# A change to a kernel

A Trainium2 kernel in raw Bass. Each change is traced through the code before it is run; then its result is given, and at the end why.

## The inputs

From the reference program:

~~~python
D_MODEL = 1024
BATCH = 1
SEQ = 512
DEPTH = 2
DEC_BATCH = 1
DEC_SEQ = 32
PAST_LEN = 512
CHUNK = 64
Q_BLOCK = 128
D_FF = 2816
N_SUB = 3
MLA_HEADS = 8
MLA_NOPE = 64
MLA_ROPE = 32
MLA_V = 64
Q_RANK = 256
KV_RANK = 128
MLA_IN = Q_RANK + KV_RANK + MLA_ROPE
RET_HEADS = 8
RET_DK = 64
RET_DV = 64
RET_IN = 2 * RET_HEADS * RET_DK + 2 * RET_HEADS * RET_DV
D_IN = MLA_IN + RET_IN
D_MIX = MLA_HEADS * MLA_V + RET_HEADS * RET_DV
ROPE_BASE = 10000.0
EPS = 1e-6
MLA_SCALE = (MLA_NOPE + MLA_ROPE) ** -0.5
RET_SCALE = RET_DK ** -0.5
NEG_INF = -1e30
kernel_name = "hybrid_mla_retention_streaming_step"
_drawn_inputs = setup_inputs
def setup_inputs(seed: int = 0) -> dict:
    key = jax.random.key(seed)
    ks = jax.random.split(key, 24)
    f32 = jnp.float32
    nrm = lambda k, shape, scale: jax.random.normal(k, shape, f32) * scale
    return {
        'x_prompt': nrm(ks[0], (BATCH, SEQ, D_MODEL), 1.0),
        'x_sample': nrm(ks[1], (DEC_BATCH, DEC_SEQ, D_MODEL), 1.0),
        'cache_kv_latent': nrm(ks[2], (DEPTH, DEC_BATCH, PAST_LEN, KV_RANK), 1.0),
        'cache_k_rope': nrm(ks[3], (DEPTH, DEC_BATCH, PAST_LEN, MLA_ROPE), 1.0),
        'state_ret': nrm(ks[4], (DEPTH, DEC_BATCH, RET_HEADS, RET_DK, RET_DV), 0.5),
        'c_prompt': nrm(ks[5], (BATCH, D_MODEL), 1.0),
        'c_sample': nrm(ks[6], (DEC_BATCH, D_MODEL), 1.0),
        'ada_w': nrm(ks[7], (DEPTH, D_MODEL, 3 * N_SUB * D_MODEL), 0.3 * D_MODEL ** -0.5),
        'ada_b': nrm(ks[8], (DEPTH, 3 * N_SUB * D_MODEL), 0.02),
        'norm_pre': 1.0 + nrm(ks[9], (DEPTH, N_SUB, D_MODEL), 0.05),
        'norm_post': 1.0 + nrm(ks[10], (DEPTH, N_SUB, D_MODEL), 0.05),
        'ffn_w1': nrm(ks[11], (DEPTH, 2, D_MODEL, D_FF), D_MODEL ** -0.5),
        'ffn_w3': nrm(ks[12], (DEPTH, 2, D_MODEL, D_FF), D_MODEL ** -0.5),
        'ffn_w2': nrm(ks[13], (DEPTH, 2, D_FF, D_MODEL), D_FF ** -0.5),
        'w_in': nrm(ks[14], (DEPTH, D_MODEL, D_IN), D_MODEL ** -0.5),
        'q_norm': 1.0 + nrm(ks[15], (DEPTH, Q_RANK), 0.05),
        'kv_norm': 1.0 + nrm(ks[16], (DEPTH, KV_RANK), 0.05),
        'w_uq': nrm(ks[17], (DEPTH, Q_RANK, MLA_HEADS * (MLA_NOPE + MLA_ROPE)), Q_RANK ** -0.5),
        'w_uk': nrm(ks[18], (DEPTH, KV_RANK, MLA_HEADS * MLA_NOPE), KV_RANK ** -0.5),
        'w_uv': nrm(ks[19], (DEPTH, KV_RANK, MLA_HEADS * MLA_V), KV_RANK ** -0.5),
        'w_out': nrm(ks[20], (DEPTH, D_MIX, D_MODEL), D_MIX ** -0.5),
    }
def setup_inputs(seed=0):
    import zlib
    import numpy as np
    out = dict(_drawn_inputs(seed))
    spreads = {}
    factors = {'cache_k_rope': 3.931, 'norm_post': 3.379, 'q_norm': 8.0}
    for name, (base, spread) in spreads.items():
        noise = np.random.default_rng([zlib.crc32(name.encode()), seed]).standard_normal(out[name].shape)
        drawn = base * np.exp(spread * noise) if base else spread * noise
        out[name] = __import__('jax').numpy.asarray(drawn.astype(out[name].dtype))
    for name, factor in factors.items():
        out[name] = (out[name] * factor).astype(out[name].dtype)
    return out
~~~

## The kernel

This version passes the check below. Parts that the changes do not touch are left out, as marked.

~~~python
from contextlib import ExitStack
import numpy as np
import concourse.bass as bass
from concourse import mybir
F32 = mybir.dt.float32
F32R = mybir.dt.float32r
BF16 = mybir.dt.bfloat16
ALU = mybir.AluOpType
ACT = mybir.ActivationFunctionType
AX = mybir.AxisListType
P = 128
D = 1024
DEPTH = 2
NP_, NS = 512, 32
T = NP_ + NS
# ... lines 16 to 20 left out
KD = D // P
FT = D_FF // P
# ... lines 23 to 31 left out
UP_C = 2 * FT
# ... lines 33 to 42 left out
CH = UP_C + DN_C + MIX_C + UP_C + DN_C
FFN_C = (0, UP_C + DN_C + MIX_C)
MIX_C0 = UP_C + DN_C
assert CH % 2 == 0 and UP_C % 4 == 0 and DN_C % 4 == 0 and MIX_C % 4 == 0
MODS = 9 * KD
ADA_RING = 4
ADA_A = 48
ADA_B = 24
COL_A = 2 * ADA_A // ADA_RING + 8
COL_B = 2 * ADA_B // ADA_RING + 4
N_CONST = 9
# ... lines 54 to 66 left out
    def __init__(self, sem, per_layer, before=0):
        self.sem, self.per_layer, self.before = sem, per_layer, before
    def at(self, layer, n):
        return layer * self.per_layer + (self.before + n)
def streaming_trunk(nc, a, o):
    ctx = ExitStack()
    with ctx:
        def sb(name, shape, dt=F32):
            return ctx.enter_context(nc.sbuf_tensor(name, shape, dt))
# ... lines 76 to 90 left out
                            total += int(np.prod(shape[1:])) * 4
                    size = max(size, total)
            return made, size
        def signal(name, per_layer, before=0):
# ... lines 95 to 100 stand in the diff
        wide_s = sb("wide_s", [P, 2, TW])
        wide_v = sb("wide_v", [P, 2, TW])
        tmp_s, tmp_v = wide_s[:, :, 0:T], wide_v[:, :, 0:T]
        root = sb("root", [P, T])
        wide_rinv = sb("wide_rinv", [P, TW])
        rinv = wide_rinv[:, 0:T]
        squares = sb("squares", [P, T])
        ones = sb("ones", [P, P])
        mods = sb("mods", [P, 2, MODS])
        mul_pre = sb("mul_pre", [P, 3, 2, KD])
        mul_post = sb("mul_post", [P, 3, 2, KD])
        row_max, neg_max, exp_sum, inv_sum = (sb(n, [P, 8]) for n in ("row_max", "neg_max", "exp_sum", "inv_sum"))
        acc = sb("acc", [P, 2, ADA_RING])
        gains = sb("gains", [P, 3])
        junk = [tmp_v[:, v, :].bitcast(BF16)[:, 0:D] for v in range(2)]
        ident = sb("ident", [P, P])
        half_ones = sb("half_ones", [P, P])
        k_decay = sb("k_decay", [P, 4, 4, 2])
        k_decays = sb("k_decays", [NS, HEADS])
        cross = sb("cross", [P, 4, 2, NS])
        own_head = sb("own_head", [P, 4, NS])
        state_decay = sb("state_decay", [P, 4])
        ada_b = sb("ada_b", [P, DEPTH * MODS + 16])
        g_pre = sb("g_pre", [P, DEPTH * 3 * KD + KD])
        g_post = sb("g_post", [P, DEPTH * 3 * KD])
        g_lat = sb("g_lat", [P, DEPTH * 3])
        eps = sb("eps", [P, 1])
        eps_root = sb("eps_root", [P, 1])
        tok_root = sb("tok_root", [P, TOK])
        tok_inv = sb("tok_inv", [P, TOK])
        neg_row = sb("neg_row", [P, 64])
        scratch = sb("scratch", [P, 24])
        hm, size = overlay([
            [("h_hi", [P, KD, TW], F32R), ("h_lo", [P, KD, TW], F32R)],
            [("ada_w", [P, ADA_RING, D], F32), ("ada_end", [P, KD * TW - ADA_RING * D], F32),
# ... lines 136 to 142 left out
        sb("h_space", [P, size // 4])
        h_hi, h_lo, o_ffn, ada_w = hm["h_hi"], hm["h_lo"], hm["o_ffn"], hm["ada_w"]
        decay, mla_hi, mla_lo, ret_hi, ret_lo = hm["decay"], hm["mla_hi"], hm["mla_lo"], hm["ret_hi"], hm["ret_lo"]
        um, size = overlay([
            [("u_hi", [P, FT, T], F32R), ("u_lo", [P, FT, T], F32R)],
            [("kv", [P, T], F32), ("kpe", [P, T], F32), ("q_nope", [P, 4, T], F32), ("q_pe", [P, 2, T], F32),
             ("ret_v", [P, 4, T], F32), ("ret_g", [P, 4, T], F32), ("kv_tok", [P, P], F32),
             ("w_ukv", [P, 8, P], F32), ("state_in", [P, 4, VD], F32), ("state_p", [P, 4, VD], F32),
             [[("z_tmp", [P, 2, TW], F32)], [("k_n", [P, 4, 512], F32)]],
             [[("kpe_swap", [P, T], F32), ("q_pe_swap", [P, 2, T], F32), ("rope_tab", [P, 4, T], F32)],
              [("ret_st1", [P, 2, TRI], F32), ("v_first", [P, 2, 512], F32)]],
             [[("ret_q", [P, 4, T], F32), ("ret_k", [P, 4, T], F32),
               [[("zq", [P, 2, T], F32), ("qn_hi", [P, 2, T], F32R), ("qn_lo", [P, 2, T], F32R)],
                [("v_tok", [P, 5, 512], F32)]]],
              [("prob", [P, 2, 2, 512], F32), ("pt", [P, 2, 2, 512], F32),
# ... lines 158 to 163 stand in the diff
        ret_v, ret_g, kv_tok, w_ukv, ret_q, ret_k = (
            um[n] for n in ("ret_v", "ret_g", "kv_tok", "w_ukv", "ret_q", "ret_k"))
        kpe_swap, q_pe_swap, rope_tab, v_tok, state_in, zq = (
# ... lines 167 to 173 stand in the diff
        v_mla = [um["v_first"][:, 0, :], um["v_first"][:, 1, :], squares[:, 0:512], root[:, 0:512]]
        o_lats, cache_kv, cache_pe, cache_tok, o_mix = (
            um[n] for n in ("o_lats", "cache_kv", "cache_pe", "cache_tok", "o_mix"))
        ps = ctx.enter_context(nc.psum_tensor("ps", [P, 8, 512], F32))
# ... lines 178 to 186 left out
            return ps[:, bank:bank + 2, :].rearrange("p b n -> p (b n)")[:, 0:T]
        def c_psum(v):
            return ps[:, 4 + 2 * v:6 + 2 * v, :].rearrange("p b n -> p (b n)")
        landed = [signal(f"landed{i}", 16 * CH // 2) for i in range(2)]
# ... lines 191 to 199 stand in the diff
        x_sq = signal("x_sq", 24)
        sums = signal("sums", 3 * SUMS, 2)
        sq_added = signal("sq_added", 3 * SQ, 2)
        rooted = signal("rooted", 6)
        inverted = signal("inverted", 6)
        inv_spread = signal("inv_spread", 3)
        h_high = signal("h_high", 54)
        h_ready = signal("h_ready", 54)
        H_AT = (0, 18, 36)
# ... lines 209 to 273 left out
        cache_new = signal("cache_new", 4)
        stored = signal("stored", 16 * 4)
        const_first = signal("const_first", 0)
        const_in = signal("const_in", 0)
# ... lines 278 to 283 stand in the diff
        @block.sync
        def _(sp):
            def load_ada(tile, slot):
                sp.dma_start(ada_w[:, slot, :], a["ada"][bass.ds(tile, 1)].rearrange("a p n -> p (a n)"))\
                    .then_inc(ada_landed[slot].sem, 16)
            def load_chunk(l, c, slot, src, width):
                sp.wait_ge(lo_done.sem, lo_done.at(l, c - 1))
# ... lines 291 to 307 stand in the diff
            for t, n in consts:
# ... lines 309 to 315 stand in the diff
                ahead = 3 if s == 0 else 0
                def load_dn(i, k):
                    load_chunk(l, base + UP_C + i * 4 + k, k % 2,
                               a["w_dn"][bass.ds((l * 2 + s) * DN_C + i * 4 + k, 1)], DN_T * P)
                def ada_tile(i, t):
                    sp.wait_ge(ada_done.sem, ada_done.at(l, 2 * first + 2 * per * i + 2 * (t - ADA_RING + 1)))
                    load_ada(l * MODS + 16 + first + i * per + t, t % ADA_RING)
                def down(i, ada=True):
                    for k in range(4):
                        load_dn(i, k)
                        for t in range(k * per // 4, (k + 1) * per // 4) if ada else ():
                            ada_tile(i, t - ahead)
                load_dn(0, 0)
                load_dn(0, 1)
                sp.wait_ge(w_used.sem, w_used.at(l, base + UP_C))
                for t in range(ADA_RING):
                    load_ada(l * MODS + 16 + first + t, t)
                load_dn(0, 2)
                load_dn(0, 3)
                for t in range(ADA_RING, per - ahead):
                    ada_tile(0, t)
                with sp.Fori(1, 4 - s) as i:
# ... lines 338 to 340 left out
                for t in range(per - ahead, per) if s == 0 else ():
                    ada_tile(3, t)
            for l in range(DEPTH):
                ffn(l, 0)
                for c in range(MIX_C):
                    load_chunk(l, MIX_C0 + c, c % 2, a["w_mix"][bass.ds(l * MIX_C + c, 1)], KD * P)
                    if c == 1:
                        sp.wait_ge(w_used.sem, w_used.at(l, MIX_C0))
                        sp.dma_start(rope_tab[:, :, :], a["rope"]).then_inc(tables.sem, 16)
                        sp.dma_start(state_in[:, :, :], a["state"][bass.ds(l, 1)].rearrange("a p i v -> p (a i) v"))\
                            .then_inc(tables.sem, 16)
                    if c == Z_C + 1:
                        sp.wait_ge(w_used.sem, w_used.at(l, MIX_C0 + Z_C))
                        sp.dma_start(w_ukn[:, :, :], a["ukn"][bass.ds(l, 1)].rearrange("a r n -> r (a n)"))\
                            .then_inc(ukn_in.sem, 16)
                    if c == Z_C + UQ_C:
                        sp.dma_start(decay[:, :, :], a["decay"]).then_inc(decay_in.sem, 16)
                    if c == OUT_C0 + 1:
                        sp.wait_ge(kv_ready.sem, kv_ready.at(l, 1))
                        sp.dma_start(o["kv"][bass.ds(l, 1)].rearrange("a p n -> p (a n)"), kv[:, :]).then_inc(stored.sem, 16)
                        sp.wait_ge(rope.sem, rope.at(l, 3))
                        sp.dma_start(o["kpe"][bass.ds(l, 1)].rearrange("a p n -> p (a n)"), kpe[0:ROPE, :]).then_inc(stored.sem, 16)
                        sp.wait_ge(st_ev.sem, st_ev.at(l, 16))
                        sp.dma_start(o["state_p"][bass.ds(l, 1)].rearrange("a p i v -> p (a i) v"), state_p[:, :, :])\
                            .then_inc(stored.sem, 16)
                        sp.dma_start(o["state_s"][bass.ds(l, 1)].rearrange("a p i v -> p (a i) v"), state_in[:, :, :])\
                            .then_inc(stored.sem, 16)
                        sp.wait_ge(ro_mm.sem, ro_mm.at(l, 4))
                        sp.dma_start(cache_kv[:, 0:PAST], a["cache_kv"][bass.ds(l, 1)].rearrange("a p n -> p (a n)"))\
                            .then_inc(caches.sem, 16)
                        sp.dma_start(cache_pe[:, 0:PAST], a["cache_pe"][bass.ds(l, 1)].rearrange("a p n -> p (a n)"))\
                            .then_inc(caches.sem, 16)
                        sp.dma_start(cache_tok[:, :, :], a["cache_tok"][bass.ds(l, 1)].rearrange("a p b r -> p (a b) r"))\
                            .then_inc(caches.sem, 16)
                ffn(l, 1)
            for m in range(KD):
                sp.wait_ge(x_new[m % 2].sem, x_new[m % 2].at(DEPTH - 1, 2 * (KD // 2) + m // 2 + 1))
                sp.dma_start(o["y"][:, m, :], x[:, m, :]).then_inc(y_out.sem, 16)
            sp.wait_ge(y_out.sem, 16 * KD)
            sp.wait_ge(stored.sem, stored.at(DEPTH, 0))
        @block.gpsimd
        def _(pool):
# ... lines 383 to 389 left out
            def add_square(l, j, m, buf):
                pool.wait_ge(out_sq.sem, out_sq.at(l, j * KD + m + 1))
                pool.wait_ge(sq_added.sem, sq_added.at(l, j * SQ + N_EARLY + m))
                pool.tensor_tensor(squares[:, :], squares[:, :], tmp_s[:, buf, :], ALU.add).then_inc(sq_added.sem, 1)
            def add_first_squares(l, j):
                pool.wait_ge(out_sq.sem, out_sq.at(l, j * KD + 2))
                pool.tensor_tensor(squares[:, :], tmp_s[:, 0, :], tmp_s[:, 1, :], ALU.add).then_inc(sq_added.sem, 2)
            def add_x_squares(l, j, m):
                pool.wait_ge(x_sq.sem, x_sq.at(l, j * KD + m + 1))
                if m == 1:
                    pool.tensor_tensor(squares[:, :], tmp_s[:, 0, :], tmp_s[:, 1, :], ALU.add).then_inc(sq_added.sem, 2)
                else:
                    pool.wait_ge(sq_added.sem, sq_added.at(l, j * SQ + m))
                    pool.tensor_tensor(squares[:, :], squares[:, :], tmp_s[:, m % 2, :], ALU.add)\
                        .then_inc(sq_added.sem, 1)
            def add_odd(l, j, m):
                pool.wait_ge(x_prod.sem, x_prod.at(l, j * KD + m + 1))
                pool.tensor_tensor(x[:, m, :], x[:, m, :], tmp_v[:, 1, :], ALU.add).then_inc(x_new[1].sem, 1)
# ... lines 408 to 417 left out
            def ffn(l, s):
                turn_over(l, 2 * s, FFN_C[s])
                with pool.Fori(2, UP_C // 2) as i:
                    for k in range(2):
                        low(l, FFN_C[s] + i * 2 + k, k, KD * P)
                for i in range(3):
                    for k in range(2):
                        low(l, FFN_C[s] + UP_C + i * 2 + k, k, DN_T * P)
                add_first_squares(l, 2 * s)
                with pool.Fori(0, 2) as i:
                    for m in range(2):
                        for k in range(2):
                            low(l, FFN_C[s] + UP_C + i * 4 + 2 * (m + 3) + k, k, DN_T * P)
                        add_square(l, 2 * s, i * 2 + m + 2, m)
                for k in range(2):
                    low(l, FFN_C[s] + UP_C + 2 * (KD - 1) + k, k, DN_T * P)
                add_square(l, 2 * s, KD - 2, 0)
            for l in range(DEPTH):
                ffn(l, 0)
                turn_over(l, 1, MIX_C0)
                with pool.Fori(2, (OUT_C0 + 2) // 2) as i:
# ... lines 439 to 451 left out
                    if m < KD - 2:
                        low(l, MIX_C0 + OUT_C0 + m + 2, m % 2, KD * P)
                    add_square(l, 1, m, m % 2)
# ... lines 455 to 466 stand in the diff
                for t in range(2):
                    n = slice(t * half, (t + 1) * half)
                    pe.matmul(ps[:, bank + t, 0:half], wh, hi[:, n], start=start, stop=False)
# ... lines 470 to 484 left out
            def spread(l, n, bank):
                pe.wait_ge(inverted.sem, inverted.at(l, 2 * n + 2))
                for b in range(4):
                    pe.transpose(ps[:, bank, b * P:(b + 1) * P], tok_inv[:, b:b + 1].to_broadcast([P, P]), ident[:, :])
                pe.transpose(ps[:, bank + 1, 0:NS], tok_inv[P - NS:P, 4:5].to_broadcast([NS, P]),
# ... lines 490 to 496 stand in the diff
                        for t in range(2):
                            n = slice(t * HW, (t + 1) * HW)
                            pe.matmul(ps[:, 2 * w + t, 0:HW], w_hi[:, w, k * P:(k + 1) * P], h_hi[:, k, n],
                                      start=k == 0, stop=False)
                            pe.matmul(ps[:, 2 * w + t, 0:HW], w_lo[:, w, k * P:(k + 1) * P], h_hi[:, k, n],
                                      start=False, stop=False)
                for w in range(2):
                    for k in range(KD):
                        if w == 0:
                            pe.wait_ge(h_ready.sem, h_ready.at(l, H_AT[j] + 2 + 2 * k + 2))
# ... lines 507 to 523 left out
            def up(l, s):
                base = FFN_C[s]
                def feature(i, f, w):
                    pe.wait_ge(lo_done.sem, lo_done.at(l, base + i * 4 + 2 * f + w + 1))
                    for k in range(KD):
                        last = tile3(4 * f + 2 * w, w, k, h_hi[:, k, :], h_lo[:, k, :], k == 0, k == KD - 1, HW)
# ... lines 530 to 535 left out
                with pe.Fori(1, FT // 2) as i:
# ... lines 537 to 540 left out
            def out_tiles(l, j, chunk0, per_tile, chunk_tiles, operand, ready):
# ... lines 542 to 558 left out
                with pe.Fori(1, KD // 2) as i:
# ... lines 560 to 562 left out
                if j != 1:
                    pe.wait_ge(ada_done.sem, ada_done.at(l, 2 * (ADA_A if j == 0 else ADA_A + ADA_B)))
# ... lines 565 to 568 left out
            def ffn(l, s):
# ... lines 570 to 573 left out
                out_tiles(l, 2 * s, FFN_C[s] + UP_C, 2, DN_T, lambda k: (u_hi[:, k, :], u_lo[:, k, :]), ready)
            def mixer(l):
                def z_tile(z, bank, slot, evacuated=None):
                    if evacuated is not None:
                        pe.wait_ge(z_mul.sem, z_mul.at(l, evacuated))
                    pe.wait_ge(lo_done.sem, lo_done.at(l, MIX_C0 + z + 1))
                    for k in range(KD):
                        last = tile3(bank, slot, k, h_hi[:, k, :], h_lo[:, k, :], k == 0, k == KD - 1, HW)
# ... lines 582 to 827 left out
                        pe.wait_ge(at_ev.sem, at_ev.at(l, NU))
                    if k >= 4:
                        pe.wait_ge(mla_low.sem, mla_low.at(l, 5))
# ... lines 831 to 836 stand in the diff
                ffn(l, 1)
        @block.scalar
        def _(act):
            def used(l, c):
                act.wait_ge(w_used.sem, w_used.at(l, c + 1))
            def high(l, c, slot, width):
                act.wait_ge(w_used.sem, w_used.at(l, c - 1))
                act.wait_ge(landed[slot].sem, landed[slot].at(l, 16 * (c // 2) + 16))
                nc.scalar.copy(w_hi[:, slot, 0:width], raw[:, slot, 0:width]).then_inc(hi_done.sem, 1)
            def high_at(l, base, i2, k, width):
# ... lines 847 to 849 left out
                nc.scalar.copy(w_hi[:, k, 0:width], raw[:, k, 0:width]).then_inc(hi_done.sem, 1)
            def root_of(l, sig, n, bank, count):
                nc.scalar.activation(halves(root[:, :]), pair(bank), ACT.Sqrt, bias=eps[:, 0:1],
                                     scale=1.0 / count).then_inc(sig.sem, 1)
            def token_root(l, n, bank):
# ... lines 855 to 867 stand in the diff
                        nc.scalar.activation(h_hi[:, m, n], x[:, m, n], ACT.Copy,
                                             scale=mul_pre[:, j, v, m:m + 1]).then_inc(h_high.sem, 1)
                def squared(m):
                    if m < 2:
                        act.wait_ge(sums.sem, sums.at(l, j * SUMS))
                    elif m < N_EARLY + 2:
                        act.wait_ge(sq_added.sem, sq_added.at(l, j * SQ + max(2, m - 1)))
# ... lines 875 to 886 stand in the diff
                root_of(l, rooted, 2 * j, 6, D)
                high(l, next_chunk + 3, 1, KD * P)
            def up(l, s):
                base = FFN_C[s]
                def tile(i, f, last_width, ahead=True):
                    n = s * FT + i * 2 + f
                    for k in range(2) if ahead else ():
                        high_at(l, base, i * 2 + f + 1, k, last_width if f else KD * P)
                    act.wait_ge(up_out.sem, up_out.at(l, 2 * n + 1))
                    for v, at in enumerate((slice(0, NP_), slice(NP_, T))):
                        nc.scalar.activation(wide_s[:, f, at], wide_s[:, f, at], ACT.Silu,
                                             bias=wide_s[:, f, T + 2 * v:T + 2 * v + 1]).then_inc(up_silu.sem, 1)
                    act.wait_ge(up_mul.sem, up_mul.at(l, 2 * n + 2))
                    nc.scalar.copy(u_hi[:, bass.ds(i * 2 + f, 1), :].rearrange("p a n -> p (a n)"),
                                   tmp_v[:, f, :]).then_inc(up_hi.sem, 1)
                tile(0, 0, KD * P, ahead=False)
                tile(0, 1, KD * P)
                with act.Fori(1, FT // 2 - 1) as i:
# ... lines 905 to 908 left out
            def out_tiles(l, j, chunk0, per_tile, chunk_tiles, o_buf):
                nc.scalar.activation(eps_root[:, :], eps[:, :], ACT.Sqrt)
                def tile(m, mm, i2, next_chunk=None):
                    if i2 is not None and per_tile == 2:
                        for k in range(2):
                            high_at(l, chunk0, m + 1, k, chunk_tiles * P)
                    elif i2 is not None:
                        high_at(l, chunk0, i2, mm, chunk_tiles * P)
                    if next_chunk is not None:
                        high(*next_chunk, 0, KD * P)
# ... lines 919 to 921 left out
                    if m == KD - 1:
                        if next_chunk is not None:
                            high(next_chunk[0], next_chunk[1] + 1, 1, KD * P)
                        act.wait_ge(sums.sem, sums.at(l, (j + 1) * SUMS))
                        token_root(l, 2 * j + 1, 4)
                    act.wait_ge(columns.sem, columns.at(l, (6, COL_A, COL_A + 6)[j]))
# ... lines 928 to 938 left out
            def ffn(l, s):
# ... lines 940 to 942 left out
                nc.scalar.copy(ps[:, 4:8, :].rearrange("p b n -> p (b n)"),
                               c_all[:, :, :].rearrange("p v n -> p (v n)")).then_inc(c_placed.sem, 1)
                out_tiles(l, 2 * s, FFN_C[s] + UP_C, 2, DN_T, o_ffn)
            def mixer(l):
                pre_scale(l, 1, MIX_C0)
                def z_out(z, buf, dst, func=ACT.Identity):
                    act.wait_ge(z_mul.sem, z_mul.at(l, z + 1))
                    nc.scalar.activation(dst[:, 0:NP_], z_tmp[:, buf, 0:NP_], func, bias=z_tmp[:, buf, T:T + 1])
                    nc.scalar.activation(dst[:, NP_:T], z_tmp[:, buf, NP_:T], func, bias=z_tmp[:, buf, T + 2:T + 3])\
# ... lines 952 to 955 left out
                for z in range(Z_EARLY):
                    if z >= 2:
                        high(l, MIX_C0 + z + 2, z % 2, KD * P)
# ... lines 959 to 967 left out
                def latents_high():
# ... lines 969 to 971 left out
                    for k in range(2):
                        nc.scalar.copy(qn_hi[:, k, :], tmp_v[:, k, :]).then_inc(q_high.sem, 1)
# ... lines 974 to 983 left out
                for n in range(8):
# ... lines 985 to 988 left out
                    nc.scalar.copy(halves(uq_dst[n]), pair(RING[n % 4])).then_inc(uq_ev.sem, 1)
                for n in range(5):
                    act.wait_ge(tok_mm.sem, tok_mm.at(l, n + 1))
                    w = P if n < 4 else NS
                    nc.scalar.copy(v_tok[0:w, n, :], ps[0:w, TOK_BANK[n], :]).then_inc(tok_ev.sem, 1)
                act.wait_ge(tok_mm.sem, tok_mm.at(l, 6))
                nc.scalar.copy(kv_tok[0:NS, :], ps[0:NS, 5, 0:P]).then_inc(tok_ev.sem, 1)
# ... lines 996 to 999 left out
                for n in range(4):
                    act.wait_ge(kn_mm.sem, kn_mm.at(l, n + 1))
                    nc.scalar.copy(k_n[:, n, :], ps[:, KN_BANK[n], :]).then_inc(kn_ev.sem, 1)
                for n in range(4):
# ... lines 1004 to 1007 left out
                    nc.scalar.copy(v_mla[b], ps[:, bank, :]).then_inc(vt_ev.sem, 1)
                high(l, MIX_C0 + ukv, ukv % 2, KD * P)
# ... lines 1010 to 1013 left out
                nc.scalar.copy(ret_v[:, :, 512:T], ps[:, 7, 0:4 * NS].rearrange("p (a n) -> p a n", a=4))\
# ... lines 1015 to 1019 left out
                for n in range(4):
                    act.wait_ge(ro_mm.sem, ro_mm.at(l, n + 1))
                    nc.scalar.copy(ret_v[:, n, 0:512], ps[:, 6 + n % 2, :]).then_inc(ro_ev.sem, 1)
# ... lines 1023 to 1025 left out
                    if n == 3:
                        act.wait_ge(qa_mm.sem, qa_mm.at(l, 1))
                        for hh in range(2):
                            last = nc.scalar.copy(q_abss[:, hh:HEADS:2, :],
# ... lines 1030 to 1033 left out
                    if n < 2:
                        high(l, MIX_C0 + OUT_C0 + n, (OUT_C0 + n) % 2, KD * P)
# ... lines 1036 to 1054 left out
                def turned(u):
# ... lines 1056 to 1059 left out
                    if kind == "p":
                        w = (j + 1) * P
                        nc.scalar.copy(pt[:, u % 2, :, 0:w], ps[:, 4:6, 0:w]).then_inc(at_ev.sem, 1)
                    else:
                        nc.scalar.copy(pt[0:NS, u % 2, 1, 0:P], ps[0:NS, 5, 0:P])
                        nc.scalar.copy(pt[:, u % 2, 0, :], ps[:, 4, :]).then_inc(at_ev.sem, 1)
                def heads_high(i):
                    kind, n = ITEMS[i]
                    act.wait_ge(pv_mm.sem, pv_mm.at(l, LAST_UNIT[i] + 1))
                    nc.scalar.copy(mla_hi[:, n, 0:512], ps[:, 6 + i % 2, :]).then_inc(mla_high.sem, 1)
                exponential(0)
                for u in range(NU):
# ... lines 1072 to 1074 left out
                    if u in (2, 4, 6, 8):
                        n = u // 2 - 1
                        act.wait_ge(ret_gate.sem, ret_gate.at(l, n + 1))
                        nc.scalar.copy(ret_hi[:, n, :], ret_v[:, n, :]).then_inc(ret_high.sem, 1)
# ... lines 1079 to 1081 left out
                nc.scalar.copy(mla_hi[:, :, 512:T], ps[:, 6, 0:4 * NS].rearrange("p (a n) -> p a n", a=4))\
                    .then_inc(mla_high.sem, 1)
                heads_high(len(ITEMS) - 1)
                act.wait_ge(stored.sem, stored.at(l, 64))
                out_tiles(l, 1, MIX_C0 + OUT_C0, 1, KD, o_mix)
# ... lines 1087 to 1092 stand in the diff
                mixer(l)
                ffn(l, 1)
        @block.vector
        def _(dve):
# ... lines 1097 to 1107 left out
            def ada_group(l, land_n, n0, done0, cols, before_group=0, first_ffn=False):
                for t in range(ADA_RING):
                    if before_group is None:
                        dve.wait_ge(ada_landed[t].sem, 16 * (land_n + 1))
                    else:
                        dve.wait_ge(ada_landed[t].sem, ada_landed[t].at(l, land_n * 16 + 16))
                    if t == 0 and before_group is None:
                        if cols:
                            dve.wait_ge(columns.sem, cols)
                    elif t == 0:
                        dve.wait_ge(columns.sem, columns.at(l, cols))
                        dve.wait_ge(up_lo.sem, up_lo.at(l, FT if first_ffn else 2 * FT))
                        dve.wait_ge(c_placed.sem, c_placed.at(l, 1 if first_ffn else 2))
                    for v in range(2):
                        if before_group is None:
                            if done0 or t:
                                dve.wait_ge(ada_done.sem, 2 * (done0 + t) + v - 1)
                        else:
                            dve.wait_ge(ada_done.sem, ada_done.at(l, 2 * done0 + (2 * t + v - 1)))
                        c_row = c_all[:, v, :] if before_group is None else c_psum(v)
# ... lines 1128 to 1133 stand in the diff
                for v in range(2):
                    bias = ada_b[:, bass.ds(before_col(l, before_group, done0), ADA_RING)]
# ... lines 1136 to 1142 stand in the diff
                    v_.scalar_tensor_tensor(out=mul_pre[:, j, v, :], in0=mods[:, v, c:c + KD], scalar=1.0,
                                            in1=g_pre[:, bass.ds(layer_of * 3 * KD + j * KD, KD)],
                                            op0=ALU.add, op1=ALU.mult).then_inc(columns.sem, 1)
            def post_columns(l, j):
                for v in range(2):
                    c = (3 * j + 2) * KD
                    v_.scalar_tensor_tensor(out=mul_post[:, j, v, :], in0=mods[:, v, c:c + KD],
                                            scalar=1.0 if j == 1 else 0.5,
                                            in1=g_post[:, bass.ds(l * 3 * KD + j * KD, KD)],
                                            op0=ALU.mult, op1=ALU.mult).then_inc(columns.sem, 1)
            def turn_over(post, pre):
                if post is not None:
# ... lines 1155 to 1158 left out
                    for m in range(KD):
# ... lines 1160 to 1164 left out
                        if m % 2 == 0 or m == KD - 1:
                            dve.wait_ge(x_prod.sem, x_prod.at(l, j * KD + m + 1))
                            v_.tensor_tensor(x[:, m, :], x[:, m, :], tmp_v[:, m % 2, :], ALU.add)\
                                .then_inc(x_new[m % 2].sem, 1)
# ... lines 1169 to 1175 stand in the diff
                                         mods[:, v, c:c + KD].unsqueeze(2).to_broadcast([P, KD, 2]),
                                         h_hi[:, :, T + 2 * v:T + 2 * v + 2].bitcast(F32),
                                         ALU.subtract).then_inc(h_ready.sem, 1)
                    for m in range(KD):
                        dve.wait_ge(h_high.sem, h_high.at(l, H_AT[j] + 2 + 2 * m + 2))
                        for v, n in enumerate(GROUPS):
                            v_.scalar_tensor_tensor(out=h_lo[:, m, n], in0=x[:, m, n], scalar=mul_pre[:, j, v, m:m + 1],
                                                    in1=h_hi[:, m, n].bitcast(F32), op0=ALU.mult, op1=ALU.subtract)\
# ... lines 1184 to 1186 left out
            def ffn(l, s):
                with dve.Fori(0, FT // 2) as i:
                    for f in range(2):
# ... lines 1190 to 1201 left out
                        for v, at in enumerate(GROUPS):
                            v_.scalar_tensor_tensor(out=wide_v[:, f, at], in0=wide_v[:, f, at],
                                                    scalar=wide_v[:, f, T + 2 * v:T + 2 * v + 1], in1=wide_s[:, f, at],
                                                    op0=ALU.add, op1=ALU.mult).then_inc(up_mul.sem, 1)
                        dve.wait_ge(up_hi.sem, up_hi.at(l, n + 1))
                        at = bass.ds(i * 2 + f, 1)
# ... lines 1208 to 1210 left out
                if s == 0:
                    with dve.Fori(0, 2) as i:
                        ada_group(l, i, 16 + i * ADA_RING, i * ADA_RING, i * 2, first_ffn=True)
                    dve.wait_ge(columns.sem, columns.at(l, 4))
                    post_columns(l, 0)
                    with dve.Fori(2, ADA_A // ADA_RING) as i:
                        ada_group(l, i, 16 + i * ADA_RING, i * ADA_RING, i * 2 + 2, first_ffn=True)
                    dve.wait_ge(columns.sem, columns.at(l, 2 * ADA_A // ADA_RING + 2))
# ... lines 1219 to 1221 left out
                else:
                    g0 = ADA_A // ADA_RING
                    with dve.Fori(0, 2) as i:
                        ada_group(l, i + g0, 64 + i * ADA_RING, ADA_A + i * ADA_RING, i * 2 + COL_A)
                    dve.wait_ge(columns.sem, columns.at(l, COL_A + 4))
                    post_columns(l, 2)
                    with dve.Fori(0, 4) as i:
                        ada_group(l, i + (g0 + 2), i * ADA_RING, (ADA_A + 8) + i * ADA_RING, i * 2 + (COL_A + 6))
                    dve.wait_ge(columns.sem, columns.at(l, COL_A + 2 * ADA_B // ADA_RING + 2))
                    pre_columns(l, 0, l + 1)
            def mixer(l):
                def z_scaled(z):
# ... lines 1234 to 1238 left out
                    v_.tensor_tensor(halves(z_tmp[:, z % 2, :]), wide_pair(bank), halves(wide_rinv[:, :]), ALU.mult)\
# ... lines 1240 to 1244 left out
                v_.tensor_copy(gains[:, :], g_lat[:, bass.ds(l * 3, 3)]).then_inc(gains_in.sem, 1)
# ... lines 1246 to 1279 left out
                for g in range(2):
                    for t in (ret_q, ret_k):
                        dve.wait_ge(z_ev.sem, z_ev.at(l, Z_EARLY + 4 * g + (4 if t is ret_k else 2)))
# ... lines 1283 to 1333 left out
                for i in range(4):
# ... lines 1335 to 1338 left out
                    v_.tensor_tensor(k_tok[:, :, :].rearrange("p b (h d) -> p b h d", h=2),
                                     ps[:, 4, :].rearrange("p (b h d) -> p b h d", b=4, h=2),
                                     k_decay[:, i, :, :].unsqueeze(3).to_broadcast([P, 4, 2, RDK]), ALU.mult)\
# ... lines 1342 to 1350 left out
                    for hh in range(2):
                        r = slice(64 * hh, 64 * hh + 64)
                        v_.tensor_copy(state_p[r, i, :], ps[r, 5, hh * VD:(hh + 1) * VD]).then_inc(st_ev.sem, 1)
                        v_.scalar_tensor_tensor(out=state_in[r, i, :], in0=state_in[r, i, :],
                                                scalar=state_decay[r, i:i + 1],
                                                in1=ps[r, 5, P + hh * VD:P + (hh + 1) * VD],
                                                op0=ALU.mult, op1=ALU.add).then_inc(st_ev.sem, 1)
# ... lines 1358 to 1370 left out
                for g in range(2):
                    v_.tensor_tensor(q_pes[:, g, :, :], q_pe[:, g, 512:T].unsqueeze(1).to_broadcast([P, 4, NS]),
# ... lines 1373 to 1423 left out
                        heads_low(i) if kind == "p" else latents_out(i)
                dve.wait_ge(mla_high.sem, mla_high.at(l, 4))
                v_.tensor_tensor(mla_lo[:, :, 512:T], ps[:, 6, 0:4 * NS].rearrange("p (a n) -> p a n", a=4),
# ... lines 1427 to 1443 stand in the diff
                turn_over((l, 1, o_mix), (l, 2))
                ffn(l, 1)
            turn_over((DEPTH - 1, 2, o_ffn), None)
OUTS = {"y": (P, KD, T), "kv": (DEPTH, P, T), "kpe": (DEPTH, ROPE, T),
        "state_p": (DEPTH, P, 4, VD), "state_s": (DEPTH, P, 4, VD)}
def tables():
# ... lines 1450 to 1461 left out
    head = np.arange(HEADS).reshape(4, 2)
# ... lines 1463 to 1474 left out
def tiles(w, n_k, n_c):
    w = w.reshape(*w.shape[:-2], n_k, P, n_c, P)
    return np.moveaxis(w, -2, -4).swapaxes(-2, -3)
def kernel(**inputs):
# ... lines 1479 to 1481 left out
    L = DEPTH
    def feature_major(t):
        return t.T.reshape(KD, P, T).transpose(1, 0, 2)
# ... lines 1485 to 1490 stand in the diff
    a["ada_b"] = np.concatenate([bias, bias[:16]], 0).T
    pre = f["norm_pre"].reshape(L * 3 * KD, P)
    a["g_pre"] = np.concatenate([pre, pre[:KD]], 0).T
    a["g_post"] = f["norm_post"].reshape(L * 3 * KD, P).T
    a["g_lat"] = np.concatenate([f["q_norm"].reshape(L, 2, P), f["kv_norm"].reshape(L, 1, P)], 1).reshape(L * 3, P).T
    w1, w3 = (tiles(f[n], KD, FT) for n in ("ffn_w1", "ffn_w3"))
    a["w_up"] = np.stack([w1, w3], 3).reshape(L * 2 * UP_C, P, KD * P)
    w2 = tiles(f["ffn_w2"], FT, KD)
    w2 = w2.reshape(L, 2, KD, P, 2, DN_T * P).transpose(0, 1, 2, 4, 3, 5)
    a["w_dn"] = w2.reshape(L * 2 * DN_C, P, DN_T * P)
# ... lines 1501 to 1508 left out
    for first, second in (parts[:2], parts[2:]):
        for i in range(2):
            for part, at in ((first, 0), (first, 1), (second, 0), (second, 1)):
                tile = i + 2 * at if part is parts[0] or part is parts[1] else 2 * i + at
                cols.append(part[tile * P:(tile + 1) * P])
    w_in = tiles(f["w_in"][:, :, np.concatenate(cols)], KD, Z_C).reshape(L, Z_C, P, KD * P)
# ... lines 1515 to 1519 left out
    uq = uq.reshape(L, 2, 4, P, 2 * P).transpose(0, 1, 3, 2, 4).reshape(L, 2, P, KD * P)
    uk = f["w_uk"].transpose(0, 2, 1).reshape(L, 4, P, P).transpose(0, 2, 1, 3).reshape(L, P, 4 * P)
# ... lines 1522 to 1524 left out
    w_out = tiles(w_out, KD, KD).reshape(L, KD, P, KD * P)
    a["w_mix"] = np.concatenate([w_in, uq, ukv, w_out], 1).reshape(L * MIX_C, P, KD * P)
    a["ukn"] = f["w_uk"]
    a["state"] = f["state_ret"][:, 0].reshape(L, 4, P, VD).transpose(0, 2, 1, 3)
# ... lines 1529 to 1531 left out
    a["cache_tok"] = cache.reshape(L, 4, P, KV_RANK).transpose(0, 2, 1, 3)
# ... lines 1533 to 1539 left out
    y = y.transpose(1, 0, 2).reshape(D, T).T
    kv, kpe = kv.transpose(0, 2, 1)[:, None], kpe.transpose(0, 2, 1)[:, None]
    def state_of(s):
        s = s.transpose(0, 2, 1, 3)
        return np.ascontiguousarray(s.reshape(L, 1, HEADS, RDK, VD))
# ... lines 1545 to 1547 left out
~~~

## The check

Each version is built for the chip and then run in the instruction-level simulator with its race detector on. The run must end, and the outputs must be finite and agree with the reference within bounds. A version can fail by a data race, a semaphore race, a deadlock, NaN or inf, wrong values, a read of memory that it has not written, or a refusal by the build. The simulator fills memory that was never written with NaN and refuses most reads of bytes that still belong to an earlier tile. The race detector takes semaphore waits and drains, with what follows from them, as order. Queue order serves between TensorE's matmuls and transposes, except in the row-tile case below; on another engine it does not order a compute instruction's write after an earlier compute instruction's read, whatever the distance. It also counts as data races, when nothing orders them, two engines on one PSUM bank and 32-partition quadrant, reads included; two matmuls from different row tiles of one tiling mode into one bank and quadrant; and two Pool instructions in which different Q7 cores both read or both write the same 16 partitions, the cores being counted from each operand's start partition. A wait on an engine's compute instruction covers its earlier compute instructions. Most reads of SBUF or PSUM bytes last written under another tensor's name are refused, padding included.

## Change 1, to the kernel above

~~~diff
--- before.py
+++ after.py
@@ -95,6 +95,7 @@
             return Signal(ctx.enter_context(nc.semaphore(name)), per_layer, before)
         x = sb("x", [P, KD, T])
         c_all = sb("c_all", [P, 2, D])
+        c_col = sb("c_col", [P, KD, 2])
         raw = sb("raw", [P, 2, DN_T * P])
         w_hi = sb("w_hi", [P, 2, DN_T * P], F32R)
         w_lo = sb("w_lo", [P, 2, DN_T * P], F32R)
@@ -158,6 +159,7 @@
                ("q_abss", [P, HEADS, NS], F32), ("q_pes", [P, 2, 4, NS], F32), ("o_lats", [P, HEADS, NS], F32),
                ("cache_kv", [P, T], F32), ("cache_pe", [P, T], F32), ("cache_tok", [P, 4, P], F32)]]],
             [("o_mix", [P, KD, T], F32)],
+            [("ada_first", [P, KD, KD * P], F32)],
         ])
         sb("u_space", [P, size // 4])
         u_hi, u_lo, kv, kpe, q_nope, q_pe = (um[n] for n in ("u_hi", "u_lo", "kv", "kpe", "q_nope", "q_pe"))
@@ -167,7 +169,7 @@
             um[n] for n in ("kpe_swap", "q_pe_swap", "rope_tab", "v_tok", "state_in", "zq"))
         qn_hi, qn_lo, state_p, k_tok = um["qn_hi"], um["qn_lo"], um["state_p"], hm["k_tok"]
         ret_st = [hm["ret_st0"], um["ret_st1"]]
-        z_tmp = um["z_tmp"]
+        z_tmp, ada_first = um["z_tmp"], um["ada_first"]
         ret_root, q_cross, ret_ss, k_toks = hm["ret_root"], hm["q_cross"], hm["ret_ss"], hm["k_toks"]
         q_abss, q_pes, pt, prob, k_n = (um[n] for n in ("q_abss", "q_pes", "pt", "prob", "k_n"))
         w_ukn = k_tok
@@ -191,9 +193,9 @@
         hi_done = signal("hi_done", CH)
         lo_done = signal("lo_done", CH, 2)
         w_used = signal("w_used", CH, 2)
-        ada_landed = [signal(f"ada_landed{i}", 16 * MODS // ADA_RING, 16 * 16 // ADA_RING) for i in range(ADA_RING)]
-        ada_done = signal("ada_done", 2 * MODS, 2 * 16)
-        columns = signal("columns", COL_A + COL_B, 10)
+        ada_landed = [signal(f"ada_landed{i}", 16 * MODS // ADA_RING, 16 * KD // ADA_RING) for i in range(ADA_RING)]
+        ada_done = signal("ada_done", 2 * MODS, 2 * KD)
+        columns = signal("columns", COL_A + COL_B, 8)
         c_placed = signal("c_placed", 2)
         x_prod = signal("x_prod", 24)
         x_new = [signal(f"x_new{i}", 12, 4) for i in range(2)]
@@ -278,6 +280,10 @@
         x_in = signal("x_in", 0)
         c_in = signal("c_in", 0)
         c_act = signal("c_act", 0)
+        c_col_in = signal("c_col_in", 0)
+        c_col_act = signal("c_col_act", 0)
+        shift_in = signal("shift_in", 0)
+        shift_mm = signal("shift_mm", 0)
         filled = signal("filled", 0)
         y_out = signal("y_out", 0)
         block = ctx.enter_context(nc.Block())
@@ -291,17 +297,33 @@
                 sp.dma_start(raw[:, slot, 0:width], src.rearrange("a p n -> p (a n)"))\
                     .then_inc(landed[slot].sem, 16)
             sp.dma_start(c_all[:, :, :], a["c"].partition_broadcast(P)).then_inc(c_in.sem, 16)
+            sp.dma_start(c_col[:, :, :], a["c_col"]).then_inc(c_col_in.sem, 16)
+            def load_scale(t):
+                if t >= ADA_RING:
+                    sp.wait_ge(ada_done.sem, 2 * (t - ADA_RING + 1))
+                load_ada(KD + t, t % ADA_RING)
+            def load_shift(f):
+                sp.dma_start(ada_first[:, f, :], a["ada_first"][bass.ds(f, 1)].rearrange("a p n -> p (a n)"))\
+                    .then_inc(shift_in.sem, 16)
+            def load_first(c):
+                load_chunk(0, c, c, a["w_up"][bass.ds(c, 1)], KD * P)
             for t in range(ADA_RING):
-                load_ada(t, t)
+                load_scale(t)
             sp.dma_start(ada_b[:, :], a["ada_b"]).then_inc(const_first.sem, 16)
             sp.dma_start(g_pre[:, :], a["g_pre"]).then_inc(const_first.sem, 16)
-            for t in range(ADA_RING, 12):
-                sp.wait_ge(ada_done.sem, 2 * (t - ADA_RING + 1))
-                load_ada(t, t % ADA_RING)
+            load_shift(0)
+            load_scale(4)
+            load_first(0)
+            load_scale(5)
+            load_shift(1)
+            load_scale(6)
+            load_shift(2)
+            load_scale(7)
             sp.dma_start(x[:, :, :], a["x"]).then_inc(x_in.sem, 16)
-            for t in range(12, 16):
-                sp.wait_ge(ada_done.sem, 2 * (t - ADA_RING + 1))
-                load_ada(t, t % ADA_RING)
+            load_shift(3)
+            load_first(1)
+            for f in range(4, KD):
+                load_shift(f)
             consts = [(ident, "ident"), (half_ones, "half_ones"), (k_decay, "k_decay"), (k_decays, "k_decays"),
                       (cross, "cross"), (own_head, "own_head"), (state_decay, "state_decay"),
                       (g_post, "g_post"), (g_lat, "g_lat")]
@@ -309,7 +331,7 @@
                 sp.dma_start(t[tuple([slice(None)] * len(t.shape))], a[n]).then_inc(const_in.sem, 16)
             def ffn(l, s):
                 base = FFN_C[s]
-                with sp.Fori(0, UP_C // 2) as i:
+                with sp.Fori(0 if l or s else 1, UP_C // 2) as i:
                     for k in range(2):
                         load_chunk(l, base + i * 2 + k, k, a["w_up"][bass.ds((l * 2 + s) * UP_C + i * 2 + k, 1)], KD * P)
                 first, per = ((0, ADA_A // 4), (ADA_A, ADA_B // 3))[s]
@@ -455,12 +477,22 @@
                 ffn(l, 1)
             for m in range(1, KD - 1, 2):
                 add_odd(DEPTH - 1, 2, m)
+        def scaled_first(l, j):
+            return 0 if l or j else 5
         @block.tensor
         def _(pe):
             pe.wait_ge(filled.sem, 1)
             for n, sig in enumerate((w_used, sums)):
                 for k in range(2):
                     pe.matmul(ps[:, 2 * n + k, 0:P], ones[:, :], ones[:, :], start=True, stop=True).then_inc(sig.sem, 1)
+            def first_shift():
+                pe.wait_ge(c_col_act.sem, 1)
+                for f in range(KD):
+                    pe.wait_ge(shift_in.sem, 16 * (f + 1))
+                    for k in range(KD):
+                        last = pe.matmul(ps[:, 7, 2 * f:2 * f + 2], ada_first[:, f, k * P:(k + 1) * P], c_col[:, k, :],
+                                         start=k == 0, stop=k == KD - 1)
+                last.then_inc(shift_mm.sem, 1)
             def tile3(bank, slot, kk, hi, lo, start, stop, half=HT):
                 wh = w_hi[:, slot, kk * P:(kk + 1) * P]
                 wl = w_lo[:, slot, kk * P:(kk + 1) * P]
@@ -490,7 +522,7 @@
                              ident[P - NS:P, P - NS:P]).then_inc(inv_spread.sem, 1)
             def first_tiles(l, j, chunk):
                 for k in range(KD):
-                    pe.wait_ge(h_high.sem, h_high.at(l, H_AT[j] + 2 + 2 * k + 2))
+                    pe.wait_ge(h_high.sem, h_high.at(l, max(H_AT[j] + 2 + 2 * k + 2, 2 + 2 * scaled_first(l, j))))
                     for w in range(2):
                         if k == 0:
                             pe.wait_ge(lo_done.sem, lo_done.at(l, chunk + w + 1))
@@ -831,6 +863,7 @@
                 def operand(k):
                     return (ret_hi[:, k, :], ret_lo[:, k, :]) if k < 4 else (mla_hi[:, k - 4, :], mla_lo[:, k - 4, :])
                 out_tiles(l, 1, MIX_C0 + OUT_C0, 1, KD, operand, ready)
+            first_shift()
             for l in range(DEPTH):
                 ffn(l, 0)
                 mixer(l)
@@ -855,13 +888,6 @@
                 nc.scalar.activation(tok_root[:, :], by_token(bank), ACT.Sqrt, bias=eps[:, 0:1], scale=1.0 / D)\
                     .then_inc(rooted.sem, 1)
             def pre_scale(l, j, next_chunk):
-                act.wait_ge(columns.sem, columns.at(l, COL_A if j else 0))
-                for v in range(2):
-                    c = 3 * j * KD
-                    nc.scalar.copy(h_hi[:, :, T + 2 * v:T + 2 * v + 2],
-                                   mods[:, v, c:c + KD].unsqueeze(2).to_broadcast([P, KD, 2])).then_inc(h_high.sem, 1)
-                if not (l or j):
-                    high(l, next_chunk + 1, 1, KD * P)
                 def scaled(m):
                     act.wait_ge(x_new[m % 2].sem, x_new[m % 2].at(l, (j - 1) * (KD // 2) + m // 2 + 1))
                     for v, n in enumerate((slice(0, NP_), slice(NP_, T))):
@@ -875,12 +901,26 @@
                     else:
                         act.wait_ge(sums.sem, sums.at(l, j * SUMS + m - N_EARLY - 1))
                     nc.scalar.activation(tmp_s[:, m % 2, :], x[:, m, :], ACT.Square).then_inc(x_sq.sem, 1)
-                for m in range(3):
+                def shift_columns():
+                    act.wait_ge(columns.sem, columns.at(l, COL_A if j else 0))
+                    for v in range(2):
+                        c = 3 * j * KD
+                        nc.scalar.copy(h_hi[:, :, T + 2 * v:T + 2 * v + 2],
+                                       mods[:, v, c:c + KD].unsqueeze(2).to_broadcast([P, KD, 2])).then_inc(h_high.sem, 1)
+                if l or j:
+                    shift_columns()
+                else:
+                    act.wait_ge(columns.sem, 6)
+                    for m in range(scaled_first(l, j)):
+                        scaled(m)
+                    high(l, next_chunk + 1, 1, KD * P)
+                    shift_columns()
+                ahead = scaled_first(l, j) or 3
+                for m in range(0 if l or j else ahead, KD):
                     scaled(m)
-                for m in range(3, KD):
-                    scaled(m)
-                    squared(m - 3)
-                for m in range(KD - 3, KD):
+                    if m >= ahead:
+                        squared(m - ahead)
+                for m in range(KD - ahead, KD):
                     squared(m)
                 high(l, next_chunk + 2, 0, KD * P)
                 act.wait_ge(sums.sem, sums.at(l, (j + 1) * SUMS - 1))
@@ -1087,6 +1127,8 @@
             act.wait_ge(filled.sem, 3)
             act.wait_ge(c_in.sem, 16)
             nc.scalar.activation(c_all[:, :, :], c_all[:, :, :], ACT.Silu).then_inc(c_act.sem, 1)
+            act.wait_ge(c_col_in.sem, 16)
+            nc.scalar.activation(c_col[:, :, :], c_col[:, :, :], ACT.Silu).then_inc(c_col_act.sem, 1)
             high(0, 0, 0, KD * P)
             for l in range(DEPTH):
                 ffn(l, 0)
@@ -1128,6 +1170,7 @@
                         v_.tensor_tensor_reduce(junk[v], ada_w[:, t, :], c_row, 1.0, 0.0, ALU.mult,
                                                 ALU.add, acc[:, v, t:t + 1]).then_inc(ada_done.sem, 1)
                 if before_group is None:
+                    dve.wait_ge(const_first.sem, 32)
                     dve.wait_ge(ada_done.sem, 2 * (done0 + ADA_RING))
                 else:
                     dve.wait_ge(ada_done.sem, ada_done.at(l, 2 * done0 + 2 * ADA_RING))
@@ -1136,7 +1179,7 @@
                     v_.tensor_tensor(mods[:, v, bass.ds(n0, ADA_RING)], acc[:, v, :], bias, ALU.add)\
                         .then_inc(columns.sem, 1)
             def before_col(l, before_group, done0):
-                return done0 if before_group is None else l * MODS + 16 + done0
+                return KD + done0 if before_group is None else l * MODS + 16 + done0
             def pre_columns(l, j, layer_of):
                 for v in range(2):
                     c = (3 * j + 1) * KD
@@ -1169,7 +1212,7 @@
                 if pre is not None:
                     l, j = pre
                     dve.wait_ge(columns.sem, columns.at(l, COL_A if j else 0))
-                    dve.wait_ge(h_high.sem, h_high.at(l, H_AT[j] + 2))
+                    dve.wait_ge(h_high.sem, h_high.at(l, H_AT[j] + 2 + 2 * scaled_first(l, j)))
                     for v in range(2):
                         c = 3 * j * KD
                         v_.tensor_tensor(h_lo[:, :, T + 2 * v:T + 2 * v + 2],
@@ -1427,17 +1470,20 @@
                                  mla_hi[:, :, 512:T].bitcast(F32), ALU.subtract).then_inc(mla_low.sem, 1)
                 heads_low(len(ITEMS) - 1)
             dve.wait_ge(c_act.sem, 1)
-            dve.wait_ge(const_first.sem, 32)
-            for i in range(4):
-                ada_group(0, i, i * ADA_RING, i * ADA_RING, 2 * i, None)
-            dve.wait_ge(columns.sem, 8)
+            for i in range(2):
+                ada_group(0, i, KD + i * ADA_RING, i * ADA_RING, 2 * i, None)
+            dve.wait_ge(columns.sem, 4)
             pre_columns(0, 0, 0)
             dve.wait_ge(x_in.sem, 16)
-            dve.wait_ge(const_in.sem, 16 * N_CONST)
             for k in range(KD):
                 v_.memset(scratch[:, 4 + k:5 + k], 0.0).then_inc(x_new[k % 2].sem, 1)
+            dve.wait_ge(shift_mm.sem, 1)
+            for v in range(2):
+                v_.tensor_tensor(mods[:, v, 0:KD], ps[:, 7, v:2 * KD:2], ada_b[:, 0:KD], ALU.add).then_inc(columns.sem, 1)
             for l in range(DEPTH):
                 turn_over((l - 1, 2, o_ffn) if l else None, (l, 0))
+                if l == 0:
+                    dve.wait_ge(const_in.sem, 16 * N_CONST)
                 ffn(l, 0)
                 turn_over((l, 0, o_ffn), (l, 1))
                 mixer(l)
@@ -1485,6 +1531,8 @@
     a = {k: np.ascontiguousarray(v, dtype=np.float32) for k, v in tables().items()}
     a["x"] = feature_major(np.concatenate([f["x_prompt"][0], f["x_sample"][0]], 0))
     a["c"] = np.stack([f["c_prompt"][0], f["c_sample"][0]])
+    a["c_col"] = a["c"].reshape(2, KD, P).transpose(2, 1, 0)
+    a["ada_first"] = f["ada_w"][0][:, :D].reshape(KD, P, KD, P).transpose(2, 1, 0, 3).reshape(KD, P, KD * P)
     ada = f["ada_w"].transpose(0, 2, 1).reshape(L * MODS, P, D)
     a["ada"] = np.concatenate([ada, ada[:16]], 0)
     bias = f["ada_b"].reshape(L * MODS, P)
~~~

### Trace

1. The hunks, in order.
- A new SBUF tensor `c_col` [P,8,2], 64 bytes per partition.
- An overlay member `ada_first` [P,8,1024] in `u_space`, with its alias.
- `ada_landed`, `ada_done` and `columns` get smaller `before` values (32, 16, 8).
- New semaphores `c_col_in`, `c_col_act`, `shift_in`, `shift_mm`.
- The SP prologue is reordered: eight scale tiles, eight shift blocks, chunks 0 and 1. The first ffn loop then starts at 1.
- PE gains `first_shift` into PSUM bank 7, and `first_tiles` waits through `scaled_first`.
- ACT `pre_scale` scales five x tiles before the shift columns when l=j=0, and activates `c_col`.
- DVE waits `const_first` inside the group, uses bias offset KD, waits for a higher `h_high`, runs two groups instead of four, adds the shift, and moves its `const_in` wait.
- The host adds `c_col` and `ada_first`.

2. Space and names. `ada_first` is 8*1024*4 = 32768 bytes. The first overlay choice is 2*22*544*4 = 95744 bytes, so `u_space` does not grow. `ada_first` is written by SP under its own name and read by PE under that name. `u_hi` later takes those bytes: ACT writes it after `up_mul`, a DVE increment, and DVE has by then passed `shift_mm`, which sits on the last matmul. The reuse closes there.

3. Counts. Two scale groups of four tiles give 2 landings per slot, 16*2 = 32 = `16 * KD // ADA_RING`. Each tile makes two `ada_done` increments, 16 in all. `columns` gets 2+2 from the groups, 2 from `pre_columns(0, 0, 0)` and 2 from the shift, 8 in all. ACT's `act.wait_ge(columns.sem, 6)` therefore sees the scale multipliers, and `columns.at(0, 0)` = 8 sees the shift. All agree.

4. Can the prologue stall? `load_scale(4)` waits `ada_done` 2 and `load_scale(7)` waits 8. DVE supplies both from group 0, whose tiles were all issued before. Group 0 then waits `const_first` 32, and both of those DMAs are issued ahead of `load_scale(4)`. Group 1's t=0 waits `columns` 2, made by group 0. `load_first(0)` and `load_first(1)` wait `lo_done` 1 and 2, the starting offset of 2. ACT's `high(l, next_chunk + 1, 1, KD * P)` needs landed[1] at 16, from `load_first(1)`, which no later ACT work gates. No cycle appears.

5. Is `h_hi` overwriting live `ada_w`? ACT writes `h_hi` only after `columns` 6. `pre_columns` runs after `columns` 4, so after all sixteen reductions. Closed by `act.wait_ge(columns.sem, 6)`.

6. `h_high` trips. Tiles 0 to 4 give 10, and the shift columns give 12. PE's k=0 wait is max(4, 12) = 12; k=4 is max(12, 12) = 12; k=5 is 14; k=7 is 18. DVE's wait is 0+2+10 = 12. ACT's order meets each. For l or j nonzero `scaled_first` is 0 and the old numbers return. `ahead` is then 3, with the same scaled and squared sequence as before. For the first call, m=5,6,7 issue squares 0,1,2, and the rest follow as 3 to 7.

7. Bank 7. The eight groups run one after another: for each f, k=0 has `start`, k=7 has `stop`. The PSUM page of the Trainium skill says a first matmul clears the bits of the bank, not the data. The finished columns of f=0 thus survive the start of f=1. DVE reads one PSUM operand plus SBUF `ada_b`, a legal pair, after `dve.wait_ge(shift_mm.sem, 1)`. PE then proceeds to tile work on `h_high` 12, which follows `columns` 8 and hence DVE's reads. Bank 7 is safe on the printed lines.

8. Values. `ada_first` transposes to (f, input p, k, output p), so slice k*P gives the stationary block with input on partitions. `c_col` is (p, k, v), so bank columns 2f+v hold feature f for vector v, and `v:2 * KD:2` picks them. `ada_b[:, 0:KD]` is the shift bias. `KD + done0` is the scale bias. Values agree. `c_col` is read by PE after `c_col_act`, which follows `c_col_in` 16.

9. The new DMA waits. `ada_first[:, f, :]` lands with `.then_inc(shift_in.sem, 16)`, one semaphore for all eight blocks. PE does `pe.wait_ge(shift_in.sem, 16 * (f + 1))` for f = 0 to 7. Is block f certain to have landed when that value is reached? SP never waits on `shift_in`. Between blocks 0 and 1 it waits only `ada_done` and `lo_done`. Neither of those follows from a shift landing: DVE's groups read `ada_w`, `c_all` and `acc`.

10. Concretely, `for f in range(4, KD): load_shift(f)` issues blocks 4, 5, 6 and 7 back to back, with nothing between. The wait for f=4 asks 80. Blocks 0 to 3 complete give 64. The next 16 may come from block 5 or from a mix of blocks 4 to 7. The wait at f=0 has the same exposure: 16 may be reached with help from blocks 1, 2 and later.

11. Might the queue order save it? The DMA page of the Trainium skill states that completion is not FIFO per issuing engine. It also describes exactly two in-flight DMAs sharing a semaphore: the wait for 16*(k+1) can pass before DMA k has landed. Only the final wait for 128 is sound, since all eight must then be complete. The seven earlier ones are not. `landed` and `ada_landed` avoid this with one semaphore per slot, and `const_in` and `const_first` wait for their full totals.

12. Remaining places. The `x_new` memsets follow `x_in`, so ACT's reads of x are ordered through DVE. `const_in` is waited after the first `turn_over`; the printed lines of its pre half read only mods, multipliers, x and h. Part of `turn_over` is left out.

13. Weighing. Accounting, banks, overlays and values close. The fault left is `shift_in`: intermediate waits can be met by increments of different DMAs, with nothing ordering those completions. It is present by construction, from the first `pe.wait_ge(shift_in.sem, 16)`. It would also leave the matmul reading an unfinished block, but the ambiguous wait is met first. The forecast is a semaphore race.

Verdict before the run: it fails with a semaphore race (chance of passing: 17 in 100).

### Result

The version failed with a semaphore race.

~~~text
SemaphoreRace: PE (I-1695) waits for semaphore $197 shift_in >= 16, which can be met by SP (I-60) (incremented it to 16) and also by SP (I-67) (incremented it to 32): on hardware the wait may pass after either.
~~~

## Trying a fix

Steps 9 to 11 already name it: PE's `shift_in >= 16` is the f=0 wait, and I-60 and I-67 are two of SP's shift loads, reaching 16 and 32. Only the total 128 is unambiguous, so one wait for `16 * KD` before the loop serves all eight blocks.

~~~diff
--- before.py
+++ after.py
@@ -488,6 +488,6 @@
             def first_shift():
                 pe.wait_ge(c_col_act.sem, 1)
+                pe.wait_ge(shift_in.sem, 16 * KD)
                 for f in range(KD):
-                    pe.wait_ge(shift_in.sem, 16 * (f + 1))
                     for k in range(KD):
                         last = pe.matmul(ps[:, 7, 2 * f:2 * f + 2], ada_first[:, f, k * P:(k + 1) * P], c_col[:, k, :],
~~~

All eight loads are needed to reach 128, so no increment is left uncounted and every block has landed before its matmul. The old f=7 wait already asked for 128, and SP's prologue waits on nothing PE does after `first_shift`, so no new deadlock should arise. No count or space changes. The remaining risk is a second fault in left-out users of bank 7 or of the constants whose `const_in` wait moved. Chance of passing: 85 in 100.

The patched version passed the check.

The run confirms that one wait for the total closes the race, and no second fault appeared; the patched version was not run on a chip. The patch cures the fault but adds more order than needed: the matmuls on the first blocks no longer overlap the loads of the later ones. The moved `const_in` wait and bank 7, where the forecast rested on left-out lines, raised nothing in this check. No other printed place needs the same repair.

## Why change 1 failed

The deciding rule is in the DMA page of the Trainium skill: a later DMA's early engine completions can fill the count of an earlier one, so a staged wait needs a semaphore for each DMA in flight, and a shared one serves only for the total of the DMAs that can be in flight together. Before the change the shift tiles went through `ada_landed`, one semaphore per slot, and `ada_done` held back each reload. A chip would be exposed too: by that page a matmul could read part of `ada_first[:, f, :]` before it lands. No such chip run is shown (not run).

The trace in hindsight. Step 9 decided it, finding one semaphore for eight blocks and no SP wait on it. Step 10 already gave the exposure at f=0, which the message reports, and step 11 named the one sound wait, which the patched version keeps.

The patched version settles the open doubts for the simulator: the overlay, the `columns` counts, bank 7 and the smaller `before` values all stand in it unchanged. Step 12 left part of `turn_over` unseen; the verdict did not rest on it, and the patched version keeps the moved `const_in` wait.

To carry over. When a change streams several DMAs onto one semaphore and waits for partial counts, check that each DMA that a wait does not count increments the semaphore only after that wait, or only after the DMAs that it counts have completed; otherwise give each DMA in flight its own semaphore or wait for the total of those in flight together.
